# A change to a kernel

A Trainium2 kernel in Tile for eight cores. Each change is traced through the code before it is run; then its result is given, and at the end why.

## The inputs

From the reference program:

~~~python
D_MODEL = 1024
BATCH = 1
SEQ = 1024
DEPTH = 2
HEAD_DIM = 64
N_MIX_HEADS = D_MODEL // HEAD_DIM
HEADS_A = (3 * N_MIX_HEADS) // 8
HEADS_B = (3 * N_MIX_HEADS) // 8
HEADS_C = N_MIX_HEADS - HEADS_A - HEADS_B
Q_LORA = D_MODEL // 4
KV_LORA = D_MODEL // 8
QK_NOPE = HEAD_DIM
QK_ROPE = HEAD_DIM // 2
V_DIM_A = HEAD_DIM
DILATED_PAIRS = ((128, 1), (512, 4), (2048, 16))
GRID_W = 64
NA_ROWS = 8
NA_COLS = 16
NA_QCOLS = 16
NA_KCOLS = 2 * NA_COLS
D_FF = 4 * D_MODEL
ROPE_THETA = 10000.0
Q_BLOCK = 128
NORM_EPS = 1e-6
NEG_INF = -1e30
COLS_A = Q_LORA + KV_LORA + QK_ROPE
COLS_B = 3 * HEADS_B * HEAD_DIM
COLS_C = 3 * HEADS_C * HEAD_DIM
IN_COLS = COLS_A + COLS_B + COLS_C
WIDTH_A = HEADS_A * V_DIM_A
WIDTH_B = HEADS_B * HEAD_DIM
WIDTH_C = HEADS_C * HEAD_DIM
MIX_WIDTH = WIDTH_A + WIDTH_B + WIDTH_C
kernel_name = "hybrid_mla_dilated_natten_encoder"
_drawn_inputs = setup_float32
def setup_float32(seed: int = 0) -> dict:
    key = jax.random.key(0)
    ks = jax.random.split(key, 16)
    def normal(k, shape, scale):
        return jax.random.normal(k, shape, dtype=jnp.float32) * scale
    def gain(k, shape):
        return 1.0 + 0.02 * jax.random.normal(k, shape, dtype=jnp.float32)
    return {
        "x": normal(ks[0], (BATCH, SEQ, D_MODEL), 1.0),
        "g_mix": gain(ks[1], (DEPTH, D_MODEL)),
        "w_in": normal(ks[2], (DEPTH, D_MODEL, IN_COLS), D_MODEL ** -0.5),
        "q_norm": gain(ks[3], (DEPTH, Q_LORA)),
        "w_uq": normal(ks[4], (DEPTH, Q_LORA, HEADS_A * (QK_NOPE + QK_ROPE)), Q_LORA ** -0.5),
        "kv_norm": gain(ks[5], (DEPTH, KV_LORA)),
        "w_ukv": normal(ks[6], (DEPTH, KV_LORA, HEADS_A * (QK_NOPE + V_DIM_A)), KV_LORA ** -0.5),
        "rpb": normal(ks[7], (DEPTH, HEADS_C, 2 * NA_ROWS - 1, 2 * NA_COLS - 1), 0.1),
        "out_norm_a": gain(ks[8], (DEPTH, WIDTH_A)),
        "out_norm_b": gain(ks[9], (DEPTH, WIDTH_B)),
        "out_norm_c": gain(ks[10], (DEPTH, WIDTH_C)),
        "w_out": normal(ks[11], (DEPTH, MIX_WIDTH, D_MODEL), MIX_WIDTH ** -0.5),
        "g_mlp": gain(ks[12], (DEPTH, D_MODEL)),
        "w_mlp_in": normal(ks[13], (DEPTH, D_MODEL, D_FF), D_MODEL ** -0.5),
        "w_mlp_out": normal(ks[14], (DEPTH, D_FF, D_MODEL), D_FF ** -0.5),
        "g_final": gain(ks[15], (D_MODEL,)),
    }
def setup_float32(seed=0):
    import zlib
    import numpy as np
    out = dict(_drawn_inputs(seed))
    spreads = {}
    factors = {'q_norm': 6.867,
     'kv_norm': 3.184,
     'out_norm_a': 5.173,
     'out_norm_b': 5.138,
     'out_norm_c': 5.828,
     'g_mlp': 3.05,
     'g_final': 2.871}
    for name, (base, spread) in spreads.items():
        noise = np.random.default_rng([zlib.crc32(name.encode()), seed]).standard_normal(out[name].shape)
        drawn = base * np.exp(spread * noise) if base else spread * noise
        out[name] = jnp.asarray(drawn.astype(out[name].dtype))
    for name, factor in factors.items():
        out[name] = (out[name] * factor).astype(out[name].dtype)
    return out
def setup_inputs():
    return {k: jnp.asarray(v).astype(jnp.bfloat16) for k, v in setup_float32(0).items()}
~~~

## The kernel

This version passes the check below. Parts that the changes do not touch are left out, as marked.

~~~python
import numpy as np
import ml_dtypes
import concourse.bass as bass
from concourse import mybir
F32 = mybir.dt.float32
F16 = mybir.dt.float16
BF = mybir.dt.bfloat16
AF = mybir.ActivationFunctionType
OP = mybir.AluOpType
AX = mybir.AxisListType
NEG = -1e30
GROUPS = [list(range(8))]
ALL = ("core_a", "core_b", "hbm")
def input_shard_spec():
    return {
        "x": (None, ALL, None),
        "w_mlp_in": (None, None, ALL),
        "w_mlp_out": (None, ALL, None),
    }
def _tables():
    t = np.arange(1024)
    cnt = np.zeros((1024, 1024))
# ... lines 23 to 44 left out
def kernel(tc, ins, outs):
# ... lines 46 to 55 left out
    def first_block(p):
        return (p + 5) // 8 + (p + 4) // 8 + (p + 3) // 8
    win_t = first_block(nc.tensor.partition_id())
    win_g = first_block(nc.gpsimd.partition_id())
    slot_v = nc.s_assert_within(9 + 2 * first_block(pid_v) - 2 * pid_v, 1, 9)
    with tc.sbuf_pool(name="const", bufs=1) as cp, tc.sbuf_pool(name="wts", bufs=1) as wp, \
            tc.sbuf_pool(name="work", bufs=1) as sp, tc.sbuf_pool(name="work2", bufs=2) as sp2, \
            tc.psum_pool(name="pbig", bufs=3) as pb, tc.psum_pool(name="psm", bufs=1) as ps, tc.psum_pool(name="pacc", bufs=1) as pacc:
        def big(dt=F32, shape=(128, 1024), name="big"):
            return pb.tile(list(shape), dt, name=name, tag="big")
        def sm(dt=F32, shape=(128, 512), name="sm"):
            return ps.tile(list(shape), dt, name=name, tag="sm")
        def acc():
            return pacc.tile([128, 512], F32, name="acc", tag="acc")
        x_bf = sp2.tile([128, 1024], BF, name="x_bf", tag="hn")
        nc.sync.dma_start(out=x_bf[:], in_=ins["x"][0])
        ident_b = cp.tile([128, 128], BF, name="ident_b")
        nc.scalar.dma_start(out=ident_b[:], in_=id_d[:, :])
        gain_bf = cp.tile([54, 128], BF, name="gain_bf")
        row = 0
        gains = {}
        for nm, n, q in (("g_mix", 8, nc.sync), ("q_norm", 2, nc.sync), ("kv_norm", 1, nc.scalar), ("out_norm_a", 3, nc.scalar), ("out_norm_b", 3, nc.scalar), ("out_norm_c", 2, nc.scalar), ("g_mlp", 8, nc.scalar)):
            gains[nm] = (row, n)
            q.dma_start(out=gain_bf[row:row + 2 * n, :], in_=ins[nm].rearrange("l (c p) -> (l c) p", p=128))
            row += 2 * n
        rpb_sb = cp.tile([60, 2, 31], BF, name="rpb_sb")
        nc.gpsimd.dma_start(out=rpb_sb[:], in_=ins["rpb"].rearrange("l h r u -> (h r) l u"))
        zz = cp.tile([64, 127], BF, name="zz")
        nc.gpsimd.dma_start(out=zz[:], in_=zz_d[:, :])
        rope_t = cp.tile([128, 288], F32, name="rope_t")
        nc.sync.dma_start(out=rope_t[:], in_=rope_d[bass.ds(pid * 128, 128), :])
        maskc = cp.tile([128, 10, 64], BF, name="maskc")
        nc.sync.dma_start(out=maskc[:], in_=mc_d[bass.ds(pid * 128, 128), :].rearrange("p (r c) -> p r c", c=64))
        W = {}
        def load_wi(l, nms, gate=None):
            wi = ins["w_in"][l]
            src = {"A": (0, 416), "Bk": (800, 384), "Bv": (1184, 384), "Bq": (416, 384),
                   "Ck": (1824, 256), "Cv": (2080, 256), "Cq": (1568, 256)}
            for nm in nms:
                if nm == "uq":
                    t = wp.tile([128, 2, 576], BF, name="w_uq")
                    ap = ins["w_uq"][l].rearrange("(c p) n -> p c n", p=128)
                elif nm == "ukv":
                    t = wp.tile([128, 1, 768], BF, name="w_ukv")
                    ap = ins["w_ukv"][l].rearrange("(c p) n -> p c n", p=128)
                else:
                    c0, n = src[nm]
                    t = wp.tile([128, 8, n], BF, name="w_" + nm)
                    ap = wi[:, c0:c0 + n].rearrange("(c p) n -> p c n", p=128)
                W[nm] = t
                touch(t[0:1, 0, 0:1], gate)
                nc.sync.dma_start(out=t[:], in_=ap)
        def touch(dst, gate):
            if gate is not None:
                nc.gpsimd.tensor_copy(dst, gate)
        def load_rest(l, gate):
            W["o"] = wp.tile([128, 8, 1024], BF, name="w_o")
            W["m1"] = wp.tile([128, 8, 512], BF, name="w_m1")
            W["m2"] = wp.tile([128, 4, 1024], BF, name="w_m2")
            for h in range(2):
                touch(W["o"][0:1, 4 * h, 0:1], gate)
                nc.sync.dma_start(out=W["o"][:, 4 * h:4 * h + 4, :], in_=ins["w_out"][l, 512 * h:512 * h + 512].rearrange("(c p) n -> p c n", p=128))
            for h in range(2):
                touch(W["m1"][0:1, 4 * h, 0:1], gate)
                nc.sync.dma_start(out=W["m1"][:, 4 * h:4 * h + 4, :], in_=ins["w_mlp_in"][l, 512 * h:512 * h + 512].rearrange("(c p) n -> p c n", p=128))
            for h in range(2):
                touch(W["m2"][0:1, 2 * h, 0:1], gate)
                nc.sync.dma_start(out=W["m2"][:, 2 * h:2 * h + 2, :], in_=ins["w_mlp_out"][l, 256 * h:256 * h + 256].rearrange("(c p) n -> p c n", p=128))
        load_wi(0, ["Bk", "Bv", "A", "ukv", "Bq", "uq"])
        mb = cp.tile([128, 1024], BF, name="mb")
        gfin = cp.tile([128, 1024], BF, name="gfin")
        ident = cp.tile([128, 128], F16, name="ident")
        nc.vector.tensor_copy(ident[:], ident_b[:])
        mhalf = cp.tile([128, 1], F32, name="mhalf")
# ... lines 130 to 132 left out
        gain = cp.tile([128, 54], F32, name="gain")
        nc.vector.tensor_copy(gain[:], gain_ps[:])
        def gcol(nm, l):
            r0, n = gains[nm]
            return gain[:, r0 + l * n:r0 + (l + 1) * n]
        x_sb = sp.tile([128, 1024], F32, name="x_sb")
        nc.gpsimd.tensor_copy(x_sb[:], x_bf[:])
        locA = sp.tile([128, 1158], F16, name="locA")
        nc.gpsimd.memset(locA[:], 1.0)
        locB = sp.tile([128, 768], F16, name="locB")
        locC = sp.tile([128, 512], F16, name="locC")
        mc = cp.tile([128, 4, 10, 64], BF, name="mc")
        rpt = cp.tile([64, 4, 10], BF, name="rpt")
        rpf = cp.tile([64, 4, 20], BF, name="rpf")
        nc.vector.memset(rpf[:], 0.0)
        def rstd_of(ss):
            r = sp2.tile([128, 1], F32, name="rs_r", bufs=3)
            t = sp2.tile([128, 1], F32, name="rs_t", bufs=3)
            nc.vector.tensor_scalar(t[:], ss, 1e-6, None, op0=OP.add)
            nc.gpsimd.tensor_tensor(r[:], t[:], mhalf[:], op=OP.pow)
            return r
        junk = sp.tile([128, 1024], BF, name="junk")
        def meansq(ap, n, acc_out, part=None):
            w = n if part is None else part
            nc.scalar.activation(junk[:, 0:w], ap, AF.Square, scale=float(n ** -0.5), accum_out=acc_out)
        def warm(n, src):
            t = acc()
            for _ in range(n):
                nc.tensor.matmul(t[:], ident_b[:], src, start=True, stop=True)
        def normed_T(src, gname, l, dst, after=None, ss=None, fill=(0, 0), anchor=None):
            if ss is None:
                ss = sp2.tile([128, 1], F32, name="ss")
# ... lines 165 to 168 left out
            hn = sp2.tile([128, 1024], F16, name="hn", tag="hn")
# ... lines 170 to 196 left out
        def rope(dst, src, nh, half, tab, eng, r=None):
            cs = rope_t[:, tab:tab + half]
            sn = rope_t[:, tab + half:tab + 2 * half]
            sm_ = rope_t[:, tab + 2 * half:tab + 3 * half]
            t1 = sp2.tile([128, nh, 2, half], F16, name="rope1", tag="rope1_%d" % (nh * half), bufs=1)
            t2 = sp2.tile([128, nh, 2, half], F16, name="rope2", tag="rope2_%d" % (nh * half), bufs=1)
            def mul(o, i, a):
                a = a.unsqueeze(1).broadcast_to([128, nh, half])
                if r is None:
                    nc.vector.tensor_tensor(o, i, a, op=OP.mult)
                else:
                    nc.vector.scalar_tensor_tensor(o, i, r, a, op0=OP.mult, op1=OP.mult)
            mul(t1[:, :, 0, :], src[:, :, 0, :], cs)
            mul(t2[:, :, 0, :], src[:, :, 1, :], sm_)
            mul(t1[:, :, 1, :], src[:, :, 1, :], cs)
            mul(t2[:, :, 1, :], src[:, :, 0, :], sn)
            eng.tensor_tensor(dst, t1[:], t2[:], op=OP.add)
        TA_Q, TA_K, TB_Q, TB_K = 0, 48, 96, 192
# ... lines 215 to 217 left out
        for l in range(2):
            hT = sp.tile([128, 8, 128], F16, name="hT", tag="hT")
            if l == 0:
                normed_T(x_bf, "g_mix", 0, hT)
            else:
                normed_T(x_sb, "g_mix", l, hT, ss=ss_next, fill=(6, 3), anchor=yr[3][:, 6:8, :])
            def proj(dst, w):
                for c in range(8):
                    nc.tensor.matmul(dst, hT[:, c, :], w[:, c, :], start=(c == 0), stop=(c == 7))
            qTA = sp.tile([128, 6, 128], F16, name="qTA")
            qTB = sp.tile([128, 3, 128], F16, name="qTB")
            qTC = sp.tile([128, 2, 128], F16, name="qTC")
            gatA = sp.tile([128, 8, 1158], F16, name="gatA", tag="gA")
            gatB = sp.tile([128, 8, 768], F16, name="gatB", tag="gB")
            gatC = sp.tile([128, 8, 512], F16, name="gatC", tag="gC")
            gatC24 = gatC[:].rearrange("p b (s f) -> p (b s) f", s=2)
            locCv = locC[:].rearrange("p (s f) -> p s f", s=2)
            def hv(ap, nh, half):
                return ap.rearrange("p (h t f) -> p h t f", h=nh, t=2)
            with tc.collective(replica_groups=GROUPS, shared_outs=[gatA[:], gatB[:], gatC[:]], sems=3) as cc:
                def gather(i, gat, loc):
                    cc.remote_dma_broadcast_einops(gat, loc[:], remote_sem=cc.sems[i], repeat="R p f -> S p R f")
                    cc.wait_inc(cc.sems[i], 16, acquire=[gat])
                def transposes(dst, src, n, w=128):
                    for j in range(n):
                        nc.tensor.transpose(dst[0:w, j, :], src[:, w * j:w * j + w], ident[:])
                pk = big()
                proj(pk[:, 0:384], W["Bk"])
                krB = sp.tile([128, 384], F16, name="krB")
# ... lines 247 to 249 left out
                nc.scalar.copy(locB[:, 384:768], pv[:, 0:384])
                pa = big()
                proj(pa[:, 0:160], W["A"][:, :, 256:416])
                can = sp.tile([128, 384], F16, name="can")
                nc.scalar.copy(can[:, 256:384], pa[:, 0:128])
                ssa = sp2.tile([128, 2], F32, name="ssa")
                meansq(pa[:, 0:128], 128, ssa[:, 1:2])
                rk = rstd_of(ssa[:, 1:2])
                krow = sp.tile([128, 6, 96], F16, name="krow")
                kpe = sp2.tile([128, 32], F16, name="kpe")
                tk = sm(F16, (128, 3, 128))
                transposes(tk, krB, 3)
                nc.vector.tensor_copy(locB[:, 0:384], tk[:].rearrange("p h q -> p (h q)"))
                gather(1, gatB[:], locB)
                if l == 0:
                    touch(mb[0:1, 0:1], locB[0:1, 0:1])
                    nc.sync.dma_start(out=mb[:], in_=mb_d[bass.ds(pid * 128, 128), :])
                    load_wi(0, ["Ck", "Cv", "Cq"], locB[0:1, 0:1])
                rope(kpe[:].rearrange("p (a t f) -> p a t f", a=1, t=2), pa[:, 128:160].rearrange("p (a t f) -> p a t f", a=1, t=2), 1, 16, TA_K, nc.vector)
                nc.vector.tensor_copy(krow[:, :, 64:96], kpe[:].unsqueeze(1).broadcast_to([128, 6, 32]))
                caT = sp.tile([128, 3, 128], F16, name="caT")
                tpa = big(F16, (128, 1, 128))
                transposes(tpa, can[:, 256:384], 1)
                nc.scalar.activation(caT[:, 2, :], tpa[:, 0, :], AF.Copy, scale=gcol("kv_norm", l))
                pq = big()
                proj(pq[:, 0:384], W["Bq"])
                kv = big()
                for t in range(2):
                    nc.tensor.matmul(kv[:, 512 * t:512 * t + 384], caT[:, 2, :], W["ukv"][:, 0, 384 * t:384 * t + 384], start=True, stop=True)
                kvv = kv[:].rearrange("p (t f) -> p t f", t=2)[:, :, 0:384].rearrange("p t (h d) -> p t h d", d=128)
                nc.vector.tensor_scalar(krow[:].rearrange("p (t h) d -> p t h d", t=2)[:, :, :, 0:64], kvv[:, :, :, 0:64], rk[:], None, op0=OP.mult)
                nc.scalar.activation(locA[:, 768:1158].rearrange("p (t h d) -> p t h d", t=2, d=65)[:, :, :, 0:64], kvv[:, :, :, 64:128], AF.Copy, scale=rk[:])
                krq = sp.tile([128, 384], F16, name="qrB")
                rope(hv(krq[:], 6, 32), hv(pq[:, 0:384], 6, 32), 6, 32, TB_Q, nc.vector)
                paq = big()
                proj(paq[:, 0:256], W["A"][:, :, 0:256])
                nc.scalar.copy(can[:, 0:256], paq[:, 0:256])
                meansq(paq[:, 0:256], 256, ssa[:, 0:1])
                tpk = sm(F16, (128, 6, 128))
                transposes(tpk, krow[:].rearrange("p h d -> p (h d)"), 6, 96)
                nc.vector.tensor_copy(locA[0:96, 0:768], tpk[0:96, :, :].rearrange("p h q -> p (h q)"))
                gather(0, gatA[:], locA)
                rq = rstd_of(ssa[:, 0:1])
                tpa = big(F16, (128, 2, 128))
                transposes(tpa, can[:, 0:256], 2)
                for j in range(2):
                    nc.scalar.activation(caT[:, j, :], tpa[:, j, :], AF.Copy, scale=gcol("q_norm", l)[:, j:j + 1])
                tq = sm(F16, (128, 3, 128))
                transposes(tq, krq, 3)
                nc.vector.tensor_copy(qTB[:], tq[:])
                krC = sp.tile([128, 256], F16, name="krC")
                pC = {}
                def keys_C1():
                    pC["k"] = sm()
                    proj(pC["k"][:, 0:256], W["Ck"])
                    pC["v"] = acc()
                    proj(pC["v"][:, 0:256], W["Cv"])
                def keys_C2():
                    nc.scalar.copy(krC[:], pC["k"][:, 0:256])
                def keys_C3():
                    nc.scalar.copy(locCv[:, :, 128:256], pC["v"][:, 0:256].rearrange("p (s f) -> p s f", s=2))
                def keys_C4():
                    tk = sm(F16, (128, 2, 128))
                    transposes(tk, krC, 2)
                    nc.vector.tensor_copy(locCv[:, :, 0:128].rearrange("p s (i f) -> p s i f", i=2), tk[:].rearrange("p i (s f) -> p s i f", s=2))
                    gather(2, gatC[:], locC)
                qrow = sp.tile([128, 6, 96], F16, name="qrow")
                qrC = sp.tile([128, 256], F16, name="qrC")
                def queries_A1():
                    rqs = sp2.tile([128, 1], F32, name="rqs")
                    nc.vector.tensor_scalar(rqs[:], rq[:], float(96 ** -0.5), None, op0=OP.mult)
                    wv = W["uq"][:].rearrange("p c (h d) -> p c h d", d=96)
                    qn = acc()
                    for c in range(2):
                        nc.tensor.matmul(qn[:, 0:384], caT[:, c, :], wv[:, c, :, 0:64], start=(c == 0), stop=(c == 1))
                    qp = sm()
                    for c in range(2):
                        nc.tensor.matmul(qp[:, 0:192], caT[:, c, :], wv[:, c, :, 64:96], start=(c == 0), stop=(c == 1))
                    nc.scalar.activation(qrow[:, :, 0:64], qn[:, 0:384].rearrange("p (h d) -> p h d", d=64), AF.Copy, scale=rqs[:])
                    rope(qrow[:, :, 64:96].rearrange("p h (t f) -> p h t f", t=2), hv(qp[:, 0:192], 6, 16), 6, 16, TA_Q, nc.vector, rq[:])
                def queries_A2():
                    tpq = sm(F16, (128, 6, 128))
                    transposes(tpq, qrow[:].rearrange("p h d -> p (h d)"), 6, 96)
                    nc.vector.tensor_copy(qTA[0:96, :, :], tpq[0:96, :, :])
                def queries_C1():
                    pq = sm()
                    proj(pq[:, 0:256], W["Cq"])
                    nc.scalar.mul(qrC[:], pq[:, 0:256], 0.125)
                def queries_C2():
                    tq = sm(F16, (128, 2, 128))
                    transposes(tq, qrC, 2)
                    nc.vector.tensor_copy(qTC[:], tq[:])
                kw = {}
                st_C = {}
                o_all = sp.tile([128, 1024], F32, name="o_all")
                mixT = sp.tile([128, 8, 128], F16, name="mixT")
                oacc = {}
                rsum = {}
                def div(nm, c0, h0, n, den):
                    d = 65 if nm == "A" else 64
                    o = oacc[nm]
                    rc = sp2.tile([128, n], F32, name="rc", tag="rc", bufs=2)
                    nc.vector.reciprocal(rc[:], den)
                    nc.vector.tensor_tensor(o_all[:, c0:c0 + 64 * n].rearrange("p (h d) -> p h d", d=64), o[:, 0:d * n].rearrange("p (h d) -> p h d", d=d)[:, :, 0:64], rc[:].unsqueeze(2).broadcast_to([128, n, 64]), op=OP.mult)
                def norm_stages(nm, c0, n):
                    st = {}
                    def f1():
                        ss = sp2.tile([128, 1], F32, name="ss")
                        meansq(o_all[:, 128 * c0:128 * (c0 + n)], 128 * n, ss[:])
                        st["r"] = rstd_of(ss[:])
                    def f2():
                        st["on"] = sp2.tile([128, 128 * n], F16, name="on", tag="on")
                        nc.vector.tensor_scalar(st["on"][:], o_all[:, 128 * c0:128 * (c0 + n)], st["r"][:], None, op0=OP.mult)
                    def f3():
                        tp = sm(F16, (128, n, 128))
                        transposes(tp, st["on"], n)
                        nc.vector.tensor_tensor(mixT[:, c0:c0 + n, :], tp[:], gcol(nm, l).unsqueeze(2).broadcast_to([128, n, 128]), op=OP.mult)
                    return [f1, f2, f3]
                def unit_A(h):
                    st = {}
                    def f0():
                        S = big()
                        for t in range(2):
                            nc.tensor.matmul(S[:, 512 * t:512 * t + 512], qTA[0:96, h, :], gatA[0:96, 4 * t:4 * t + 4, 128 * h:128 * h + 128], start=True, stop=True)
                        st["mh"] = sp2.tile([128, 1], F16, name="mh", tag="mh", bufs=4)
                        nc.vector.tensor_reduce(st["mh"][:], S[:], AX.X, OP.max, negate=True)
                    def f1():
                        mt = sm()
                        nc.tensor.matmul(mt[96:97, 0:128], st["mh"][:], ident[:], start=True, stop=True, tile_position=(0, 96))
                        nc.scalar.copy(qTA[96:97, h, :], mt[96:97, 0:128])
                    def f1b():
                        T = big()
                        Tv = T[:].rearrange("p (b q) -> p b q", b=8)
                        for j in range(8):
                            nc.tensor.matmul(Tv[:, j, :], gatA[0:97, j, 128 * h:128 * h + 128], qTA[0:97, h, :], start=(j % 4 == 0), stop=(j % 4 == 3), skip_group_check=True)
                        st["P"] = sp2.tile([128, 8, 128], F16, name="P", tag="P", bufs=4)
                        nc.scalar.activation(st["P"][:].rearrange("p b q -> p (b q)"), T[:], AF.Exp)
                    def f2():
                        if h == 0:
                            oacc["A"] = acc()
                        o = oacc["A"]
                        for j in range(8):
                            nc.tensor.matmul(o[:, 65 * h:65 * h + 65], st["P"][:, j, :], gatA[:, j, 768 + 65 * h:768 + 65 * h + 65], start=(j == 0), stop=(j == 7), skip_group_check=True)
                        if h == 5:
                            div("A", 0, 0, 6, o[:, 0:390].rearrange("p (h d) -> p h d", d=65)[:, :, 64])
                    return [f0, f1, f1b, f2] + (norm_stages("out_norm_a", 0, 3) if h == 5 else [])
                def unit_BC(nm, i):
                    st = {}
                    B = nm == "B"
                    nk, nb, nh = (1024, 8, 6) if B else (640, 5, 4)
                    qT = qTB if B else qTC
                    def f0():
                        S = [big(), big()]
                        w = nk // 2
                        for t in range(2):
                            for a in range(2):
                                lo = 64 * a
                                rhs = gatB[lo:lo + 64, 4 * t:4 * t + 4, 128 * i:128 * i + 128] if B else kw[0][lo:lo + 64, 5 * t:5 * t + 5, 64 * i:64 * i + 64]
                                nc.tensor.matmul(S[a][:, 512 * t:512 * t + w], qT[lo:lo + 64, i, :], rhs, start=True, stop=True)
                        st["s"] = []
                        for a in range(2):
                            sx = sp2.tile([128, 2, w], F32, name="sx", tag="sx", bufs=4)
                            m = sp2.tile([128, 1], F32, name="m", tag="m", bufs=6)
                            msk = (mb[:] if B else mc[:, 2 * i + a].rearrange("p r c -> p (r c)")).rearrange("p (t f) -> p t f", t=2)
                            nc.vector.tensor_tensor_reduce(out=sx[:], in0=S[a][:].rearrange("p (t f) -> p t f", t=2)[:, :, 0:w], in1=msk, scale=-1.0, scalar=3e38, op0=OP.add, op1=OP.min, accum_out=m[:])
                            st["s"].append((sx, m))
                    def f1e(between=lambda: None):
                        if i == 0:
                            rsum[nm] = sp2.tile([128, 6], F32, name="rsum", tag="rsum", bufs=2)
                        st["P"] = []
                        for a, (sx, m) in enumerate(st["s"]):
                            P = sp2.tile([128, nk], F16, name="P", tag="P", bufs=4)
                            nc.scalar.activation(P[:], sx[:].rearrange("p t f -> p (t f)"), AF.Exp, bias=m[:], scale=-1.0, accum_out=rsum[nm][:, 2 * i + a:2 * i + a + 1])
                            st["P"].append(P)
                            if a == 0:
                                between()
                    def f1t():
                        st["PT"] = []
                        for a in range(2):
                            tp = (big if a else sm)(F16, (128, 8, 128))
                            for j in range(nb):
                                nc.tensor.transpose(tp[:, j, :], st["P"][a][:, 128 * j:128 * j + 128], ident[:])
                            PT = sp2.tile([128, 8, 128], F16, name="PT", tag="PT", bufs=4)
                            (nc.scalar.copy if a and B else nc.vector.tensor_copy)(PT[:, 0:nb], tp[:, 0:nb])
                            st["PT"].append(PT)
                    def f2():
                        if i == 0:
                            oacc[nm] = acc()
                        o = oacc[nm]
                        for a, PT in enumerate(st["PT"]):
                            h = 2 * i + a
                            for j in range(nb):
                                rhs = gatB[:, j, 384 + 64 * h:384 + 64 * h + 64] if B else gatC24[:, bass.ds(2 * win_t + 2 * j + h // 2, 1), 128 + 64 * (h % 2):192 + 64 * (h % 2)]
                                nc.tensor.matmul(o[:, 64 * h:64 * h + 64], PT[:, j, :], rhs, start=(j == 0), stop=(j == nb - 1), skip_group_check=True)
                        if h == nh - 1 and B:
                            div(nm, 384, 0, nh, rsum[nm][:, 0:nh])
                    return [f0, f1e, f1t, f2]
                Bu = [unit_BC("B", i) for i in range(3)]
                Au = [unit_A(h) for h in range(6)]
                Cu = [unit_BC("C", i) for i in range(2)]
                nB = norm_stages("out_norm_b", 3, 3)
                nA = norm_stages("out_norm_a", 0, 3)
                with tc.manual_schedule(engines={mybir.EngineType.PE, mybir.EngineType.Activation, mybir.EngineType.DVE}):
                    Bu[0][0]()
                    keys_C1()
                    Bu[0][1](keys_C2)
                    keys_C3()
                    Bu[1][0]()
                    Bu[0][2]()
                    keys_C4()
                    Bu[1][1]()
                    queries_A1()
                    Bu[2][0]()
                    Bu[0][3]()
                    Bu[1][2]()
                    queries_A2()
                    Bu[2][1]()
                    Au[0][0]()
                    Bu[1][3]()
                    Bu[2][2]()
                    Au[1][0]()
                    Au[0][1]()
                    queries_C1()
                    Bu[2][3]()
                    Au[2][0]()
                    Au[1][1]()
                    Au[0][2]()
                    queries_C2()
                    nB[0]()
                    Au[3][0]()
                    Au[2][1]()
                    Au[1][2]()
                    nB[1]()
                    Au[0][3]()
                    Au[4][0]()
                    Au[3][1]()
                    Au[2][2]()
                    nB[2]()
                    Au[1][3]()
                    load_rest(l, mixT[0:1, 3, 0:1])
                    kw[0] = sp.tile([128, 10, 128], F16, name="kwin", tag="hT")
                    nc.gpsimd.tensor_copy(kw[0][:], gatC24[:, bass.ds(2 * win_g, 10), 0:128])
                    Au[5][0]()
                    Au[4][1]()
                    Au[3][2]()
                    Au[2][3]()
                    Cu[0][0]()
                    Au[5][1]()
                    Au[4][2]()
                    Au[3][3]()
                    Cu[1][0]()
                    Au[5][2]()
                    Cu[0][1]()
                    Au[4][3]()
                    Cu[1][1]()
                    Au[5][3]()
                    Cu[0][2]()
                    nA[0]()
                    Cu[1][2]()
                    Cu[0][3]()
                    nA[1]()
                    nA[2]()
                    Cu[1][3]()
                    oc = oacc["C"]
                    rc = sp2.tile([128, 4], F32, name="rc", tag="rc", bufs=2)
                    nc.vector.reciprocal(rc[:], rsum["C"][:, 0:4])
                    on = sp2.tile([128, 256], F16, name="on", tag="on")
                    nc.vector.tensor_tensor(on[:].rearrange("p (h d) -> p h d", d=64), oc[:, 0:256].rearrange("p (h d) -> p h d", d=64), rc[:].unsqueeze(2).broadcast_to([128, 4, 64]), op=OP.mult)
                    ss = sp2.tile([128, 1], F32, name="ss")
                    meansq(on[:], 256, ss[:])
                    po = big()
                    def out_ab(t):
                        for k, c in enumerate((3, 4, 5, 0, 1, 2)):
                            nc.tensor.matmul(po[:, 512 * t:512 * t + 512], mixT[:, c, :], W["o"][:, c, 512 * t:512 * t + 512], start=(k == 0), stop=(k == 5))
                    out_ab(0)
                    tp = sm(F16, (128, 2, 128))
                    transposes(tp, on, 2)
                    nc.vector.tensor_tensor(mixT[:, 6:8, :], tp[:], gcol("out_norm_c", l).unsqueeze(2).broadcast_to([128, 2, 128]), op=OP.mult)
                    rC = rstd_of(ss[:])
                    out_ab(1)
                    nc.vector.tensor_tensor(x_sb[:], x_sb[:], po[:], op=OP.add)
                    ss2 = sp2.tile([128, 2], F32, name="ss2")
                    pc = big()
                    for t in range(2):
                        for c in (6, 7):
                            nc.tensor.matmul(pc[:, 512 * t:512 * t + 512], mixT[:, c, :], W["o"][:, c, 512 * t:512 * t + 512], start=(c == 6), stop=(c == 7))
                        nc.vector.scalar_tensor_tensor(x_sb[:, 512 * t:512 * t + 512], pc[:, 512 * t:512 * t + 512], rC[:], x_sb[:, 512 * t:512 * t + 512], op0=OP.mult, op1=OP.add)
                        meansq(x_sb[:, 512 * t:512 * t + 512], 1024, ss2[:, t:t + 1], 512)
            if l == 0:
                touch(gfin[0:1, 0:1], locC[0:1, 0:1])
                nc.sync.dma_start(out=gfin[:], in_=ins["g_final"].rearrange("(o n) -> o n", o=1).broadcast_to([128, 1024]))
            ss_out = sp2.tile([128, 1], F32, name="ss")
            nc.vector.tensor_tensor(ss_out[:], ss2[:, 0:1], ss2[:, 1:2], op=OP.add)
            h2T = sp.tile([128, 8, 128], F16, name="h2T")
            hga = sp.tile([128, 4, 8, 2, 128], F16, name="hga", tag="gA")
            hg = [hga[:, t] for t in range(4)]
            yrt = [sp.tile([128, 2, 8, 256], BF, name="yr%d" % t, tag="g" + "BC"[t]) for t in range(2)]
            yr = [yrt[t // 2][:, t % 2] for t in range(4)]
            with tc.collective(replica_groups=GROUPS, shared_outs=[hga[:], yrt[0][:], yrt[1][:]], sems=8) as cc:
                def send(t):
                    cc.remote_dma_broadcast_einops(hg[t].rearrange("p r c q -> p r (c q)"), h2T[:, 2 * t:2 * t + 2, :].rearrange("p c q -> p (c q)"), remote_sem=cc.sems[t], repeat="R p f -> S p R f")
                normed_T(x_sb, "g_mlp", l, h2T, lambda t: (send(2 * t), send(2 * t + 1)), ss=ss_out, fill=(7, 0 if l == 0 else 6), anchor=mixT[:, 4:8, :])
                for t in range(4):
                    cc.wait_inc(cc.sems[t], 16, acquire=[hg[t]])
                if l == 0:
                    bias_tables(1)
                zT = sp.tile([128, 4, 1024], BF, name="zT", tag="zT")
                pz = {}
                def mm1(f, ts):
                    for t in ts:
                        for j in range(2):
                            for u in range(2):
                                nc.tensor.matmul(pz[f][:, 512 * u:512 * u + 512], W["m1"][:, 2 * t + j, 128 * f:128 * f + 128], hg[t][:, 4 * u:4 * u + 4, j, :], start=(t == 0 and j == 0), stop=(t == 3 and j == 1))
                def relu2(f):
                    for u in range(2):
                        rl = sp2.tile([128, 512], F16, name="rl", tag="P", bufs=4)
                        nc.scalar.activation(rl[:], pz[f][:, 512 * u:512 * u + 512], AF.Relu)
                        nc.vector.tensor_tensor(zT[:, f, 512 * u:512 * u + 512], rl[:], rl[:], op=OP.mult)
                for f in range(3):
                    pz[f] = big()
                for t in range(3):
                    for f in range(3):
                        mm1(f, [t])
                for f in range(3):
                    mm1(f, [3])
                    relu2(f)
                    if f == 0 and l == 0:
                        load_wi(1, ["Bk", "Bv", "A", "ukv", "Bq", "uq", "Ck", "Cv", "Cq"], zT[0:1, 0, 0:1])
                pz[3] = big()
                mm1(3, range(4))
                relu2(3)
                for t in range(4):
                    y = sp2.tile([128, 8, 256], BF, name="y", tag="sx", bufs=4)
                    for R in range(0, 8, 4):
                        py = big(F32, (128, 4, 256))
                        for k in range(4):
                            for f in range(4):
                                nc.tensor.matmul(py[:, k, :], zT[:, f, 128 * (R + k):128 * (R + k) + 128], W["m2"][:, f, 256 * t:256 * t + 256], start=(f == 0), stop=(f == 3))
                        for k in range(0, 4, 2):
                            (nc.scalar.copy if k else nc.vector.tensor_copy)(y[:, R + k:R + k + 2, :], py[:, k:k + 2, :])
                    cc.remote_dma_broadcast_einops(yr[t], y[:], remote_sem=cc.sems[4 + t], rearrange="R p S f -> S p R f")
                    cc.wait_inc(cc.sems[4 + t], 16, acquire=[yr[t]])
            ss4 = sp2.tile([128, 4], F32, name="ss4")
# ... lines 593 to 599 left out
            ss_next = sp2.tile([128, 1], F32, name="ss")
            nc.vector.tensor_reduce(ss_next[:], ss4[:], AX.X, OP.add)
        r = rstd_of(ss_next[:])
        ob = sp.tile([128, 1024], BF, name="ob", tag="zT")
        nc.vector.scalar_tensor_tensor(ob[:], x_sb[:], r[:], gfin[:], op0=OP.mult, op1=OP.mult)
        og = [sp.tile([128, 8, 512], BF, name="og%d" % t, tag="g" + "BC"[t]) for t in range(2)]
# ... lines 606 to 613 left out
~~~

## The check

Each version is built for the chip and then run in the instruction-level simulator with its race detector on. The run must end, and the outputs must be finite and agree with the reference within bounds. A version can fail by a data race, a semaphore race, a deadlock, NaN or inf, wrong values, a read of memory that it has not written, or a refusal by the build. The simulator fills memory that was never written with NaN and refuses most reads of bytes that still belong to an earlier tile. Tile gives a tile its slot at its first write; tiles of one tag take their slots in the order in which the code first writes them, while other ready work may be reordered; a deadlock over slots is found when the kernel is built. The race detector takes semaphore waits and drains, with what follows from them, as order. Queue order serves between TensorE's matmuls and transposes, except in the row-tile case below; on another engine it does not order a compute instruction's write after an earlier compute instruction's read, whatever the distance. It also counts as data races, when nothing orders them, two engines on one PSUM bank and 32-partition quadrant, reads included; two matmuls from different row tiles of one tiling mode into one bank and quadrant; and two Pool instructions in which different Q7 cores both read or both write the same 16 partitions, the cores being counted from each operand's start partition. A wait on an engine's compute instruction covers its earlier compute instructions. Most reads of SBUF or PSUM bytes last written under another tensor's name are refused, padding included.

## Change 1, to the kernel above

~~~diff
--- before.py
+++ after.py
@@ -90,7 +90,7 @@
         def load_wi(l, nms, gate=None):
             wi = ins["w_in"][l]
             src = {"A": (0, 416), "Bk": (800, 384), "Bv": (1184, 384), "Bq": (416, 384),
-                   "Ck": (1824, 256), "Cv": (2080, 256), "Cq": (1568, 256)}
+                   "Cqk": (1568, 512), "Cv": (2080, 256)}
             for nm in nms:
                 if nm == "uq":
                     t = wp.tile([128, 2, 576], BF, name="w_uq")
@@ -264,7 +264,7 @@
                 if l == 0:
                     touch(mb[0:1, 0:1], locB[0:1, 0:1])
                     nc.sync.dma_start(out=mb[:], in_=mb_d[bass.ds(pid * 128, 128), :])
-                    load_wi(0, ["Ck", "Cv", "Cq"], locB[0:1, 0:1])
+                    load_wi(0, ["Cqk", "Cv"], locB[0:1, 0:1])
                 rope(kpe[:].rearrange("p (a t f) -> p a t f", a=1, t=2), pa[:, 128:160].rearrange("p (a t f) -> p a t f", a=1, t=2), 1, 16, TA_K, nc.vector)
                 nc.vector.tensor_copy(krow[:, :, 64:96], kpe[:].unsqueeze(1).broadcast_to([128, 6, 32]))
                 caT = sp.tile([128, 3, 128], F16, name="caT")
@@ -297,24 +297,26 @@
                 tq = sm(F16, (128, 3, 128))
                 transposes(tq, krq, 3)
                 nc.vector.tensor_copy(qTB[:], tq[:])
-                krC = sp.tile([128, 256], F16, name="krC")
+                krC = sp.tile([128, 512], F16, name="krC")
                 pC = {}
                 def keys_C1():
                     pC["k"] = sm()
-                    proj(pC["k"][:, 0:256], W["Ck"])
-                    pC["v"] = acc()
-                    proj(pC["v"][:, 0:256], W["Cv"])
+                    proj(pC["k"][:], W["Cqk"])
                 def keys_C2():
-                    nc.scalar.copy(krC[:], pC["k"][:, 0:256])
+                    nc.scalar.copy(krC[:], pC["k"][:])
                 def keys_C3():
-                    nc.scalar.copy(locCv[:, :, 128:256], pC["v"][:, 0:256].rearrange("p (s f) -> p s f", s=2))
+                    pv = acc()
+                    proj(pv[:, 0:256], W["Cv"])
+                    nc.scalar.copy(locCv[:, :, 128:256], pv[:, 0:256].rearrange("p (s f) -> p s f", s=2))
                 def keys_C4():
-                    tk = sm(F16, (128, 2, 128))
-                    transposes(tk, krC, 2)
-                    nc.vector.tensor_copy(locCv[:, :, 0:128].rearrange("p s (i f) -> p s i f", i=2), tk[:].rearrange("p i (s f) -> p s i f", s=2))
+                    tk = sm(F16, (128, 4, 128))
+                    transposes(tk, krC, 4)
+                    nc.vector.tensor_copy(locCv[:, :, 0:128].rearrange("p s (i f) -> p s i f", i=2), tk[:, 2:4].rearrange("p i (s f) -> p s i f", s=2))
+                    nc.vector.tensor_scalar(qTC[:], tk[:, 0:2], 0.125, None, op0=OP.mult)
                     gather(2, gatC[:], locC)
+                    kw[0] = sp.tile([128, 10, 128], F16, name="kwin", tag="hT")
+                    nc.gpsimd.tensor_copy(kw[0][:], gatC24[:, bass.ds(2 * win_g, 10), 0:128])
                 qrow = sp.tile([128, 6, 96], F16, name="qrow")
-                qrC = sp.tile([128, 256], F16, name="qrC")
                 def queries_A1():
                     rqs = sp2.tile([128, 1], F32, name="rqs")
                     nc.vector.tensor_scalar(rqs[:], rq[:], float(96 ** -0.5), None, op0=OP.mult)
@@ -331,14 +333,6 @@
                     tpq = sm(F16, (128, 6, 128))
                     transposes(tpq, qrow[:].rearrange("p h d -> p (h d)"), 6, 96)
                     nc.vector.tensor_copy(qTA[0:96, :, :], tpq[0:96, :, :])
-                def queries_C1():
-                    pq = sm()
-                    proj(pq[:, 0:256], W["Cq"])
-                    nc.scalar.mul(qrC[:], pq[:, 0:256], 0.125)
-                def queries_C2():
-                    tq = sm(F16, (128, 2, 128))
-                    transposes(tq, qrC, 2)
-                    nc.vector.tensor_copy(qTC[:], tq[:])
                 kw = {}
                 st_C = {}
                 o_all = sp.tile([128, 1024], F32, name="o_all")
@@ -390,15 +384,13 @@
                         o = oacc["A"]
                         for j in range(8):
                             nc.tensor.matmul(o[:, 65 * h:65 * h + 65], st["P"][:, j, :], gatA[:, j, 768 + 65 * h:768 + 65 * h + 65], start=(j == 0), stop=(j == 7), skip_group_check=True)
-                        if h == 5:
-                            div("A", 0, 0, 6, o[:, 0:390].rearrange("p (h d) -> p h d", d=65)[:, :, 64])
-                    return [f0, f1, f1b, f2] + (norm_stages("out_norm_a", 0, 3) if h == 5 else [])
+                    return [f0, f1, f1b, f2] + ([])
                 def unit_BC(nm, i):
                     st = {}
                     B = nm == "B"
                     nk, nb, nh = (1024, 8, 6) if B else (640, 5, 4)
                     qT = qTB if B else qTC
-                    def f0():
+                    def f0(mid=lambda: None):
                         S = [big(), big()]
                         w = nk // 2
                         for t in range(2):
@@ -413,6 +405,8 @@
                             msk = (mb[:] if B else mc[:, 2 * i + a].rearrange("p r c -> p (r c)")).rearrange("p (t f) -> p t f", t=2)
                             nc.vector.tensor_tensor_reduce(out=sx[:], in0=S[a][:].rearrange("p (t f) -> p t f", t=2)[:, :, 0:w], in1=msk, scale=-1.0, scalar=3e38, op0=OP.add, op1=OP.min, accum_out=m[:])
                             st["s"].append((sx, m))
+                            if a == 0:
+                                mid()
                     def f1e(between=lambda: None):
                         if i == 0:
                             rsum[nm] = sp2.tile([128, 6], F32, name="rsum", tag="rsum", bufs=2)
@@ -441,22 +435,21 @@
                             for j in range(nb):
                                 rhs = gatB[:, j, 384 + 64 * h:384 + 64 * h + 64] if B else gatC24[:, bass.ds(2 * win_t + 2 * j + h // 2, 1), 128 + 64 * (h % 2):192 + 64 * (h % 2)]
                                 nc.tensor.matmul(o[:, 64 * h:64 * h + 64], PT[:, j, :], rhs, start=(j == 0), stop=(j == nb - 1), skip_group_check=True)
-                        if h == nh - 1 and B:
-                            div(nm, 384, 0, nh, rsum[nm][:, 0:nh])
+                        if h == nh - 1:
+                            div(nm, 384 if B else 768, 0, nh, rsum[nm][:, 0:nh])
                     return [f0, f1e, f1t, f2]
                 Bu = [unit_BC("B", i) for i in range(3)]
                 Au = [unit_A(h) for h in range(6)]
                 Cu = [unit_BC("C", i) for i in range(2)]
                 nB = norm_stages("out_norm_b", 3, 3)
-                nA = norm_stages("out_norm_a", 0, 3)
+                nC = norm_stages("out_norm_c", 6, 2)
                 with tc.manual_schedule(engines={mybir.EngineType.PE, mybir.EngineType.Activation, mybir.EngineType.DVE}):
                     Bu[0][0]()
                     keys_C1()
                     Bu[0][1](keys_C2)
+                    Bu[1][0](keys_C4)
                     keys_C3()
-                    Bu[1][0]()
                     Bu[0][2]()
-                    keys_C4()
                     Bu[1][1]()
                     queries_A1()
                     Bu[2][0]()
@@ -464,75 +457,68 @@
                     Bu[1][2]()
                     queries_A2()
                     Bu[2][1]()
-                    Au[0][0]()
+                    Cu[0][0]()
                     Bu[1][3]()
                     Bu[2][2]()
+                    Cu[0][1]()
+                    Cu[1][0]()
+                    Bu[2][3]()
+                    load_rest(l, o_all[0:1, 384:385])
+                    Cu[0][2]()
+                    Cu[1][1]()
+                    nB[0]()
+                    Au[0][0]()
+                    Cu[0][3]()
+                    Cu[1][2]()
+                    nB[1]()
                     Au[1][0]()
                     Au[0][1]()
-                    queries_C1()
-                    Bu[2][3]()
+                    Cu[1][3]()
+                    nB[2]()
+                    nC[0]()
                     Au[2][0]()
                     Au[1][1]()
                     Au[0][2]()
-                    queries_C2()
-                    nB[0]()
+                    nC[1]()
                     Au[3][0]()
                     Au[2][1]()
                     Au[1][2]()
-                    nB[1]()
+                    nC[2]()
                     Au[0][3]()
-                    Au[4][0]()
-                    Au[3][1]()
-                    Au[2][2]()
-                    nB[2]()
-                    Au[1][3]()
-                    load_rest(l, mixT[0:1, 3, 0:1])
-                    kw[0] = sp.tile([128, 10, 128], F16, name="kwin", tag="hT")
-                    nc.gpsimd.tensor_copy(kw[0][:], gatC24[:, bass.ds(2 * win_g, 10), 0:128])
-                    Au[5][0]()
-                    Au[4][1]()
-                    Au[3][2]()
-                    Au[2][3]()
-                    Cu[0][0]()
+                    for h in (4, 5):
+                        Au[h][0]()
+                        Au[h - 1][1]()
+                        Au[h - 2][2]()
+                        Au[h - 3][3]()
                     Au[5][1]()
                     Au[4][2]()
                     Au[3][3]()
-                    Cu[1][0]()
                     Au[5][2]()
-                    Cu[0][1]()
                     Au[4][3]()
-                    Cu[1][1]()
+                    po = big()
+                    def out_bc(t):
+                        for k, c in enumerate((3, 4, 5, 6, 7)):
+                            nc.tensor.matmul(po[:, 512 * t:512 * t + 512], mixT[:, c, :], W["o"][:, c, 512 * t:512 * t + 512], start=(k == 0), stop=(k == 4))
+                    out_bc(0)
                     Au[5][3]()
-                    Cu[0][2]()
-                    nA[0]()
-                    Cu[1][2]()
-                    Cu[0][3]()
-                    nA[1]()
-                    nA[2]()
-                    Cu[1][3]()
-                    oc = oacc["C"]
-                    rc = sp2.tile([128, 4], F32, name="rc", tag="rc", bufs=2)
-                    nc.vector.reciprocal(rc[:], rsum["C"][:, 0:4])
-                    on = sp2.tile([128, 256], F16, name="on", tag="on")
-                    nc.vector.tensor_tensor(on[:].rearrange("p (h d) -> p h d", d=64), oc[:, 0:256].rearrange("p (h d) -> p h d", d=64), rc[:].unsqueeze(2).broadcast_to([128, 4, 64]), op=OP.mult)
+                    oc = oacc["A"][:, 0:390].rearrange("p (h d) -> p h d", d=65)
+                    rc = sp2.tile([128, 6], F32, name="rc", tag="rc", bufs=2)
+                    nc.vector.reciprocal(rc[:], oc[:, :, 64])
+                    on = sp2.tile([128, 384], F16, name="on", tag="on")
+                    nc.vector.tensor_tensor(on[:].rearrange("p (h d) -> p h d", d=64), oc[:, :, 0:64], rc[:].unsqueeze(2).broadcast_to([128, 6, 64]), op=OP.mult)
                     ss = sp2.tile([128, 1], F32, name="ss")
-                    meansq(on[:], 256, ss[:])
-                    po = big()
-                    def out_ab(t):
-                        for k, c in enumerate((3, 4, 5, 0, 1, 2)):
-                            nc.tensor.matmul(po[:, 512 * t:512 * t + 512], mixT[:, c, :], W["o"][:, c, 512 * t:512 * t + 512], start=(k == 0), stop=(k == 5))
-                    out_ab(0)
-                    tp = sm(F16, (128, 2, 128))
-                    transposes(tp, on, 2)
-                    nc.vector.tensor_tensor(mixT[:, 6:8, :], tp[:], gcol("out_norm_c", l).unsqueeze(2).broadcast_to([128, 2, 128]), op=OP.mult)
+                    meansq(on[:], 384, ss[:])
+                    out_bc(1)
+                    tp = sm(F16, (128, 3, 128))
+                    transposes(tp, on, 3)
+                    nc.vector.tensor_tensor(mixT[:, 0:3, :], tp[:], gcol("out_norm_a", l).unsqueeze(2).broadcast_to([128, 3, 128]), op=OP.mult)
                     rC = rstd_of(ss[:])
-                    out_ab(1)
                     nc.vector.tensor_tensor(x_sb[:], x_sb[:], po[:], op=OP.add)
                     ss2 = sp2.tile([128, 2], F32, name="ss2")
                     pc = big()
                     for t in range(2):
-                        for c in (6, 7):
-                            nc.tensor.matmul(pc[:, 512 * t:512 * t + 512], mixT[:, c, :], W["o"][:, c, 512 * t:512 * t + 512], start=(c == 6), stop=(c == 7))
+                        for c in range(3):
+                            nc.tensor.matmul(pc[:, 512 * t:512 * t + 512], mixT[:, c, :], W["o"][:, c, 512 * t:512 * t + 512], start=(c == 0), stop=(c == 2))
                         nc.vector.scalar_tensor_tensor(x_sb[:, 512 * t:512 * t + 512], pc[:, 512 * t:512 * t + 512], rC[:], x_sb[:, 512 * t:512 * t + 512], op0=OP.mult, op1=OP.add)
                         meansq(x_sb[:, 512 * t:512 * t + 512], 1024, ss2[:, t:t + 1], 512)
             if l == 0:
@@ -574,7 +560,7 @@
                     mm1(f, [3])
                     relu2(f)
                     if f == 0 and l == 0:
-                        load_wi(1, ["Bk", "Bv", "A", "ukv", "Bq", "uq", "Ck", "Cv", "Cq"], zT[0:1, 0, 0:1])
+                        load_wi(1, ["Bk", "Bv", "A", "ukv", "Bq", "uq", "Cqk", "Cv"], zT[0:1, 0, 0:1])
                 pz[3] = big()
                 mm1(3, range(4))
                 relu2(3)
~~~

### Trace

1. The hunks in order.
- `load_wi`: `Ck` and `Cq` merge into `"Cqk": (1568, 512)`, giving a new wp tile `w_Cqk`.
- Layer-0 load list becomes `["Cqk", "Cv"]`.
- `krC` grows to 512 columns. `keys_C1` projects 512 columns into `sm`, and `keys_C2` copies 512. `keys_C3` gains the V projection into `acc`. `keys_C4` makes 4 transposes, writes `locCv[..0:128]` and `qTC`, gathers `locC`, and fills `kw[0]` (tag `hT`).
- `queries_C1` and `queries_C2` are removed.
- `unit_A` f2 loses its `div`, and its extra stages go.
- `unit_BC` f0 gets a `mid` callback after the a=0 reduce. f2 divides for C too, into `o_all` columns 768 and up.
- `nA` becomes `nC` at chunks 6 and 7.
- The schedule puts C before A. `load_rest` is gated on `o_all[0:1, 384:385]`. The tail uses A for the deferred norm: `po` takes chunks 3..7 and `pc` takes 0..2.
- Layer-1 load list uses the new names.

2. Weights. The old sources were Cq 1568..1823, Ck 1824..2079 and Cv 2080..2335. `Cqk` covers 1568..2079, so columns 0..255 are q and 256..511 are k. After four 128-column transposes, `tk[:, 0:2]` is q and `tk[:, 2:4]` is k. `qTC` takes 0:2 times 0.125 and `locCv` takes 2:4, which is right. The space is unchanged: 8·512·2 bytes against two tiles of 8·256·2.

3. PSUM widths. `proj(pC["k"][:], W["Cqk"])` writes 512 fp32, which is 2048 bytes and exactly one bank; the Trainium skill's PSUM page sets that as the limit for one matmul. `tk` is 4·128·2 = 1024 bytes, inside the `sm` slot. The single `sm` slot goes from `pC["k"]` to `tk` after `keys_C2` has read it, and `keys_C2` runs inside `Bu[0][1]`, before `keys_C4`. No slot cycle there.

4. Order of the key stages. The new schedule reads:
`Bu[0][0]()`, `keys_C1()`, `Bu[0][1](keys_C2)`, `Bu[1][0](keys_C4)`, `keys_C3()`.
Question: does every byte the gather sends have a writer before it? `gather(2, gatC[:], locC)` sends `loc[:]`, all 512 columns. With `locCv = locC[:].rearrange("p (s f) -> p s f", s=2)`, each half s has 256 columns: 0..127 hold K and 128..255 hold V. In flat columns V is 128..255 and 384..511.

5. Writers of those columns. `keys_C4` writes only `locCv[:, :, 0:128]`, flat 0..127 and 256..383. V is written only by `nc.scalar.copy(locCv[:, :, 128:256], ...)` in `keys_C3`. In the old code `keys_C3()` preceded `keys_C4()`. Now `mid()` runs `keys_C4` inside `Bu[1][0]`, and the `keys_C3()` call comes on the next line.

6. Could the framework reorder this in favour of the V copy? Dependencies come from the order in which instructions are traced. The gather's read of `locC` is traced first, so the later ScalarE write of V is a write after that read and must wait for it. The tracking therefore fixes the bad order instead of repairing it, so there is no race, but the data are wrong on every schedule.

7. Is there another initial writer? `locA` gets `nc.gpsimd.memset(locA[:], 1.0)`, while `locB` and `locC` are only allocated in the printed lines. Lines inside `normed_T` and a few around it are left out, and nothing printed suggests that they write `locC`. The pool is `sp` with `bufs=1`, and `locC` has its own default tag, so no earlier tile hands it bytes. At l=0 the gather thus reads 256 columns per partition that have never been written. At l=1 the same gather would send layer 0's V.

8. What follows downstream: `Cu[0][3]` reads `gatC24[..., 128 + 64 * (h % 2):...]` as its V operand, so unwritten data would enter the C output, `o_all`, `x_sb` and everything after. The refusal or NaN starts at the gather itself.

9. `kw[0]` with tag `hT`. It is created in `keys_C4`, while `hT` is still read by `proj(pv[:, 0:256], W["Cv"])` in the later `keys_C3`. Question: is this a slot deadlock? The `kw` copy on Pool waits for the release of `hT`, which waits for that projection on TensorE. The projection needs `acc` and `W["Cv"]`, and neither waits on `kw` or on a later Pool instruction. The first TensorE reader of `kw` is `Cu[0][0]`, much later. The ScalarE V copy waits for that projection and for the gather's read. No cycle appears.

10. The remaining rotations. `acc` (one slot) goes `pv`, `qn`, oacc B, oacc C, oacc A. `Au[0][3]` follows `Cu[1][3]`, where C is divided, and `Cu[0][3]` follows `Bu[2][3]`. Tag `P` (4): Bu[1]'s pair is consumed by `Bu[1][2]` before `Bu[2][1]`, and Bu[2]'s pair by `Bu[2][2]` before `Cu[0][1]`. `PT` (4): the Bu[1] pair is read before `Bu[2][2]` writes, and Cu[0]'s before `Cu[1][2]`. `big` (3): `po` is held from `out_bc(0)` on, and only `pc` follows it. All of these close.

11. The tail. `out_bc` reads chunks 3..7 with `start=(k == 0)` and `stop=(k == 4)`, and `nB[2]` and `nC[2]` have filled them. `pc` uses 0..2, filled from `on` with the `out_norm_a` gain and scaled by `rC` with `meansq(on[:], 384, ...)`. The algebra holds. The gate `o_all[0:1, 384:385]` is written by B's `div` in `Bu[2][3]`, just before `load_rest`.

12. Weighing: the only certain fault is the gather of `locC` ahead of its V columns, met in layer 0 on every schedule. Its direct form is a read of never-written memory, and the other form would be the NaN fill spreading to the outputs. The forecast is a failure on the read of unwritten `locC` columns, with NaN as the alternative label.

Verdict before the run: it reads memory that it has not written, or goes out of bounds (chance of passing: 4 in 100).

### Result

The version read memory that it had not written, or went out of bounds.

~~~text
concourse.bass_interp.WorkerFailure: Worker process crashed during simulation: 1 (exit code 1), 2 (exit code 1), 3 (exit code 1), 4 (exit code 1), 5 (exit code 1), 6 (exit code 1), 7 (exit code 1), 8 (exit code 1)
Worker 1 raised RuntimeError: Attempt to read data for sbuf tensor locC_225 (id: 27) accessed memory that's partially uninitialized
(The other workers' errors are in this exception's `raised`, and on stderr.)
~~~

## Trying a fix

Steps 4 to 7 found it: the message's `locC_225`, "partially uninitialized", is `locC` at the layer-0 `gather(2, gatC[:], locC)`, with flat columns 128..255 and 384..511 unwritten. `keys_C3` must run before the gather in `keys_C4`; swapping the calls supplies that and keeps the early gather.

~~~diff
--- before.py
+++ after.py
@@ -448,6 +448,6 @@
                     keys_C1()
                     Bu[0][1](keys_C2)
+                    keys_C3()
                     Bu[1][0](keys_C4)
-                    keys_C3()
                     Bu[0][2]()
                     Bu[1][1]()
~~~

The V copy is now traced before the gather, which therefore waits for all 512 columns. The last printed reader of `hT` also precedes `kw[0]`, so that slot turns over in order. No tile grows, and `acc` still goes from `pv` to `qn`. The remaining risk is a second fault hidden so far, in the early `kw[0]` copy on Pool, the C-before-A order or left-out lines. The printed rotations all close, so a pass is likely. Chance of passing: 87 in 100.

The patched version passed the check.

The pass confirms that calling `keys_C3` first cures the fault: both halves of `locC` now have their writers traced before the send. The patched version was not run on a chip. It gives up the change's placement of the V projection behind the score matmuls of `Bu[1][0]`, and keeps the early gather. Leaving the K transposes in `mid` and moving the gather and `kw[0]` copy behind `keys_C3` is another place to mend, untested.

## Why change 1 failed

The deciding rule is that a version can fail by a read of memory that it has not written; it comes from the check. Before the change, `keys_C3()` stood ahead of `keys_C4()` in the schedule, so the V copy was traced before the send of the whole tile and the send waited for it.

A chip would be harmed too (not run): peers would receive stale SBUF bytes as V in layer 0, and layer 0's V again in layer 1, both used by `Cu[0][3]` and `Cu[1][3]`.

The trace in hindsight. The forecast was right, and by the true cause. Steps 4 and 5 decided it, and step 6 rightly held that tracking fixes the bad order, so no race is reported.

Step 7 rested partly on left-out lines for its claim that nothing else initialises `locC`; the run settles that for the flagged bytes. Of step 8's two forms, refusal came, and not NaN. In the patched version the projection precedes the `kw[0]` copy, so the order that step 9 weighed no longer arises. The rotations of step 10 and the tail of step 11 keep their form there, apart from `pv` coming before `Bu[1][0]`, and that version passed.

To carry over. When a reordering moves a send of a whole tile into a callback, list every column range the send reads and check that each one's writer is still traced before it, especially where two helpers fill different halves.
